# A change to a kernel

A Trainium2 kernel in raw Bass. Each change is traced through the code before it is run; then its result is given, and at the end why.

## The inputs

From the reference program:

~~~python
D_MODEL = 1024
BATCH = 1
SEQ = 2048
DEPTH = 2
CHUNK = 64
MEM_LEN = 256
HEAD_DIM = 64
EPS = 1e-6
A_HEADS = 8
A_KV_HEADS = 2
A_WINDOW = 128
A_WIN_CHUNKS = A_WINDOW // CHUNK
B_HEADS = 8
SB_BLOCK = 128
C_HEADS = 16
C_KV_LATENT = 256
IDX_HEADS = 8
IDX_DIM = 64
C_TOPK_MAX = 256
C_BLOCK = 128
M_HEADS = 4
A_W = A_HEADS * HEAD_DIM
A_KVW = A_KV_HEADS * HEAD_DIM
B_W = B_HEADS * HEAD_DIM
C_W = C_HEADS * HEAD_DIM
M_W = M_HEADS * HEAD_DIM
EVEN_SPLITS = (A_W, A_KVW, A_KVW, A_W, B_W, B_W, B_W, B_W, M_W, M_W)
EVEN_IN = sum(EVEN_SPLITS)
EVEN_OUT = A_W + B_W + M_W
ODD_SPLITS = (C_W, C_KV_LATENT, IDX_HEADS * IDX_DIM, IDX_DIM, IDX_HEADS, C_W, M_W, M_W)
ODD_IN = sum(ODD_SPLITS)
ODD_OUT = C_W + M_W
N_EVEN = (DEPTH + 1) // 2
N_ODD = DEPTH // 2
kernel_name = 'hybrid_swa_stickbreak_dsa_memory_trunk'
_drawn_inputs = setup_inputs
def setup_inputs(seed: int = 0) -> dict:
    key = jax.random.key(seed)
    ks = jax.random.split(key, 20)
    def nrm(k, shape, scale):
        return jax.random.normal(k, shape, jnp.float32) * scale
    return {
        'x': nrm(ks[0], (BATCH, SEQ, D_MODEL), 1.0),
        'mem': nrm(ks[1], (BATCH, MEM_LEN, D_MODEL), 1.0),
        'e_norm': 1.0 + nrm(ks[2], (N_EVEN, D_MODEL), 0.02),
        'e_w_in': nrm(ks[3], (N_EVEN, D_MODEL, EVEN_IN), D_MODEL ** -0.5),
        'e_sinks': nrm(ks[4], (N_EVEN, A_HEADS), 0.5),
        'e_mem_norm': 1.0 + nrm(ks[5], (N_EVEN, D_MODEL), 0.02),
        'e_w_mem_kv': nrm(ks[6], (N_EVEN, D_MODEL, 2 * M_W), D_MODEL ** -0.5),
        'e_w_out': nrm(ks[7], (N_EVEN, EVEN_OUT, D_MODEL), EVEN_OUT ** -0.5),
        'o_norm': 1.0 + nrm(ks[8], (N_ODD, D_MODEL), 0.02),
        'o_w_in': nrm(ks[9], (N_ODD, D_MODEL, ODD_IN), D_MODEL ** -0.5),
        'o_kv_norm': 1.0 + nrm(ks[10], (N_ODD, C_KV_LATENT), 0.02),
        'o_w_uk': nrm(ks[11], (N_ODD, C_KV_LATENT, C_HEADS, HEAD_DIM), C_KV_LATENT ** -0.5),
        'o_w_uv': nrm(ks[12], (N_ODD, C_KV_LATENT, C_HEADS, HEAD_DIM), C_KV_LATENT ** -0.5),
        'o_mem_norm': 1.0 + nrm(ks[13], (N_ODD, D_MODEL), 0.02),
        'o_w_mem_kv': nrm(ks[14], (N_ODD, D_MODEL, 2 * M_W), D_MODEL ** -0.5),
        'o_w_out': nrm(ks[15], (N_ODD, ODD_OUT, D_MODEL), ODD_OUT ** -0.5),
        'final_norm': 1.0 + nrm(ks[16], (D_MODEL,), 0.02),
    }
def setup_inputs(seed=0):
    import zlib
    import numpy as np
    out = dict(_drawn_inputs(seed))
    spreads = {}
    factors = {'e_sinks': 3.945,
     'e_mem_norm': 5.96,
     'o_kv_norm': 8.0,
     'o_mem_norm': 8.0,
     'final_norm': 2.862}
    for name, (base, spread) in spreads.items():
        noise = np.random.default_rng([zlib.crc32(name.encode()), seed]).standard_normal(out[name].shape)
        drawn = base * np.exp(spread * noise) if base else spread * noise
        out[name] = __import__('jax').numpy.asarray(drawn.astype(out[name].dtype))
    for name, factor in factors.items():
        out[name] = (out[name] * factor).astype(out[name].dtype)
    return out
~~~

## The kernel

This version passes the check below. Parts that the changes do not touch are left out, as marked.

~~~python
from contextlib import ExitStack
import concourse.bass as bass
from concourse import mybir
F32 = mybir.dt.float32
BF16 = mybir.dt.bfloat16
F32R = mybir.dt.float32r
I32 = mybir.dt.int32
U32 = mybir.dt.uint32
U8 = mybir.dt.uint8
ALU = mybir.AluOpType
ACT = mybir.ActivationFunctionType
AX_X = mybir.AxisListType.X
P = 128
S = 2048
D = 1024
NT = S // P
HD = 64
EPS = 1e-6
# ... lines 19 to 21 left out
A_HEADS, B_HEADS, C_HEADS, I_HEADS, M_HEADS = 8, 8, 16, 8, 4
# ... lines 23 to 26 left out
YW = 1280
BANK = 512
# ... lines 29 to 35 left out
HT = S // 2
# ... lines 37 to 41 left out
class Scope:
# ... lines 43 to 48 left out
        self.taken = []
# ... lines 50 to 61 left out
    def sb(self, name, shape, dt=F32, side=None):
        return self.ctx.enter_context(self.nc.sbuf_tensor(self.tag + name, shape, dt, side=side))
    def ps(self, name, shape, dt=F32):
        return self.ctx.enter_context(self.nc.psum_tensor(self.tag + name, shape, dt))
    def sem(self, name):
        self.taken.append(self.ctx.enter_context(self.nc.semaphore(self.tag + name)))
        return self.taken[-1]
    def sems(self, name, n):
        return [self.sem(f"{name}{k}") for k in range(n)]
# ... lines 71 to 90 left out
    c.ident = sc.sb("ident", [P, P])
# ... lines 92 to 141 left out
def norm_rows(nc, c, src, gain, T, W, dstT=None, out=None):
    nt, kt = T // P, W // P
    pairs = nt // 2
    TPB = 4
    with Scope(nc) as sc:
# ... lines 147 to 149 left out
        ss = sc.sb("ss", [P, nt])
        rms = sc.sb("rms", [P, nt])
        rstd = sc.sb("rstd", [P, nt])
        tp = [sc.ps(f"tp{k}", [P, max(W, BANK)]) for k in range(TPB)]
        x_in = sc.sems("x_in", pairs)
        g_in = sc.sem("g_in")
        squared = sc.sem("squared")
        mean_made = sc.sem("mean_made")
        root_made = sc.sem("root_made")
        rstd_made = sc.sem("rstd_made")
        normed = sc.sem("normed")
        turned = sc.sem("turned")
        hi_made = sc.sem("hi_made")
        evacuated = sc.sem("evacuated")
        stored = sc.sem("stored")
        xv = src.rearrange("(t p) d -> p t d", p=P)
        with nc.Block() as block:
            @block.sync
            def _(sp):
# ... lines 169 to 172 left out
                if out is not None:
# ... lines 174 to 176 left out
                    sp.wait_ge(stored, 16 * nt)
            @block.scalar
            def _(act):
                def squares(q):
                    act.wait_ge(x_in[q], 16)
                    for t in range(2 * q, 2 * q + 2):
                        if t >= 2:
                            act.wait_ge(squared, t - 1)
                        nc.scalar.activation(sq[:, t % 2, :], x[:, t, :], ACT.Square, accum_out=ss[:, t:t + 1]
                                             ).then_inc(squared, 1)
                def hi_part(t):
                    act.wait_ge(turned, t + 1)
                    nc.scalar.copy(dstT[0][:, :, t * P:(t + 1) * P],
                                   tp[t % TPB][:, 0:W].rearrange("p (k t) -> p k t", k=kt)).then_inc(hi_made, 1)
                squares(0)
                for q in range(pairs):
                    if q + 1 < pairs:
                        squares(q + 1)
                    act.wait_ge(mean_made, q + 1)
                    nc.scalar.activation(rms[:, 2 * q:2 * q + 2], rms[:, 2 * q:2 * q + 2], ACT.Sqrt
                                         ).then_inc(root_made, 1)
# ... lines 198 to 204 left out
            def _(dve):
                def mean(q):
                    dve.wait_ge(squared, 2 * q + 2)
                    nc.vector.tensor_scalar(rms[:, 2 * q:2 * q + 2], ss[:, 2 * q:2 * q + 2], 1.0 / W, EPS,
                                            ALU.mult, ALU.add).then_inc(mean_made, 1)
                def normalize(t):
                    nc.vector.scalar_tensor_tensor(out=x[:, t, :], in0=x[:, t, :], scalar=rstd[:, t:t + 1],
                                                   in1=g[:], op0=ALU.mult, op1=ALU.mult).then_inc(normed, 1)
                def low_part(t):
                    dve.wait_ge(hi_made, t + 1)
                    at = slice(t * P, (t + 1) * P)
                    nc.vector.tensor_tensor(dstT[1][:, :, at], tp[t % TPB][:, 0:W].rearrange("p (k t) -> p k t", k=kt),
                                            dstT[0][:, :, at].bitcast(F32), ALU.subtract).then_inc(evacuated, 1)
                mean(0)
                for q in range(pairs):
                    dve.wait_ge(root_made, q + 1)
                    nc.vector.reciprocal(rstd[:, 2 * q:2 * q + 2], rms[:, 2 * q:2 * q + 2]).then_inc(rstd_made, 1)
                    dve.wait_ge(rstd_made, q + 1)
                    if q == 0:
                        dve.wait_ge(g_in, 16)
# ... lines 225 to 234 left out
            if dstT is not None:
                @block.tensor
                def _(pe):
                    for t in range(nt):
                        pe.wait_ge(normed, t + 1)
                        if t >= TPB:
                            pe.wait_ge(evacuated, t - TPB + 1)
                        for j in range(kt):
                            last = nc.tensor.transpose(tp[t % TPB][:, j * P:(j + 1) * P],
                                                       x[:, t, j * P:(j + 1) * P], c.ident[:])
                        last.then_inc(turned, 1)
def in_pairs(eng, n, body):
    if n // 2 > 1:
        with eng.Fori(0, n // 2) as i:
            for k in range(2):
                body(i, k)
    elif n // 2 == 1:
        for k in range(2):
            body(0, k)
    if n % 2:
        body(n // 2, 0)
def split_matmuls(nc, out, sta, mov, last):
    n = len(sta)
    for j, ((sh, sl), (mh, ml)) in enumerate(zip(sta, mov)):
        nc.tensor.matmul(out, sh, mh, start=(j == 0), stop=False)
# ... lines 260 to 266 stand in the diff
    TG = 2
    WW = 2 * P
    seg = T // len(srcT[0])
    def tokens(j, t0, n):
        return tuple(part[t0 // seg][:, j, t0 % seg:t0 % seg + n] for part in srcT)
    with Scope(nc) as sc:
        w = [sc.sb(f"w{k}", [P, KT, WW]) for k in range(2)]
        wh = [sc.sb(f"wh{k}", [P, KT, WW], F32R) for k in range(2)]
        wl = [sc.sb(f"wl{k}", [P, KT, WW], F32R) for k in range(2)]
        parts = [sc.sb(f"parts{k}", [P, 2, gw], F32R) for k in range(4)]
# ... lines 277 to 280 left out
        acc = [sc.ps(f"acc{k}", [P, BANK]) for k in range(4)]
        w_in = sc.sems("w_in", 2)
        set_up = sc.sem("set_up")
        w_hi = sc.sem("w_hi")
        w_split = sc.sem("w_split")
        summed = sc.sem("summed")
        used = sc.sem("used")
# ... lines 288 to 294 stand in the diff
        rows_out = sc.sems("rows_out", 2)
        nrow = nt * len(tm_jobs)
        nquad = nrow // TG
        jobs = nfm + len(tm_jobs)
        with nc.Block() as block:
            @block.sync
            def _(sp):
                sp.sem_inc(w_split, 2)
                for t, d in fetch:
                    sp.dma_start(t, d).then_inc(fetched, 16)
                def step(i, k):
                    sp.wait_ge(w_split, i * 2 + k + 1)
                    sp.dma_start(w[k][:, :, 0:P], w_fm[bass.ds(i * 2 + k, 1), :, :, :]
                                 .rearrange("a p k m -> p (a k) m")).then_inc(w_in[k], 16)
                in_pairs(sp, nfm, step)
                for n, (wd, _, width, _) in enumerate(tm_jobs):
                    m = nfm + n
# ... lines 312 to 321 stand in the diff
                    b = (k * ng + g) % 4
                    nc.gpsimd.tensor_tensor(parts[b][:, 1, :], parts[b][:, 1, :].bitcast(F32),
                                            parts[b][:, 0, :].bitcast(F32), ALU.subtract).then_inc(lo_made, 1)
            def weights(eng, ops, low_parts):
                eng.sem_inc(used, 2)
                ops.memset(ready[:], 0.0).then_inc(set_up, 1)
                eng.wait_ge(set_up, 1)
                def split(m, k, round_, width):
                    eng.wait_ge(used, m + 1)
                    eng.wait_ge(w_in[k], round_)
                    ops.tensor_tensor(gate[:], ready[:], ready[:], ALU.add)
                    ops.tensor_copy(wh[k][:, :, 0:width], w[k][:, :, 0:width]).then_inc(w_hi, 1)
                    eng.wait_ge(w_hi, m + 1)
                    ops.tensor_tensor(wl[k][:, :, 0:width], w[k][:, :, 0:width],
                                      wh[k][:, :, 0:width].bitcast(F32), ALU.subtract).then_inc(w_split, 1)
# ... lines 337 to 350 left out
            if beside:
# ... lines 352 to 354 left out
                block.vector(beside)
            else:
                @block.gpsimd
                def _(pool):
                    in_pairs(pool, nfm, low_parts)
                @block.vector
                def _(dve):
                    weights(dve, nc.vector, lambda i, k: None)
# ... lines 363 to 369 stand in the diff
                    pe.wait_ge(w_split, i * 2 + k + 3)
# ... lines 371 to 376 stand in the diff
                                      [tokens(j, g * gw, gw) for j in range(KT)], summed)
                    pe.wait_ge(summed, (i * 2 + k) * ng + ng)
                    pe.sem_inc(used, 1)
                in_pairs(pe, nfm, step)
                pe.wait_ge(raw_made, ng * nfm + 4)
                for n, (_, _, width, _) in enumerate(tm_jobs):
                    m = nfm + n
                    pe.wait_ge(w_split, m + 3)
                    for t in range(nt):
                        r = n * nt + t
                        pe.wait_ge(rowed, r + 1)
                        split_matmuls(nc, acc[r % 4][:, 0:width], [tokens(j, t * P, P) for j in range(KT)],
                                      [(wh[m % 2][:, j, 0:width], wl[m % 2][:, j, 0:width]) for j in range(KT)],
                                      summed)
                    pe.wait_ge(summed, ng * nfm + (n + 1) * nt)
                    pe.sem_inc(used, 1)
            @block.scalar
            def _(act):
                for k in range(4):
                    act.sem_inc(stored[k], 16)
                for k in range(2):
                    act.sem_inc(rows_out[k], 16)
                def store(i, k, g):
                    b = (k * ng + g) % 4
                    r = (i * 2 + k) * ng + g
                    act.wait_ge(lo_made, r + 1)
                    act.dma_start(fm_out[:, bass.ds((i * 2 + k) * P, P), g * gw:(g + 1) * gw].rearrange(
                        "n p t -> p n t"), parts[b][:].bitcast(F32)).then_inc(stored[b], 16)
                def step(i, k):
                    nc.scalar.copy(scale[:, k:k + 1], fm_scale[:, bass.ds(i * 2 + k, 1)]).then_inc(scale_set, 1)
                    act.wait_ge(scale_set, i * 2 + k + 1)
                    for g in range(ng):
                        b = (k * ng + g) % 4
                        act.wait_ge(stored[b], (i * 32 + k * 16 + 16) if ng == 4 else (i * 16 + 16))
                        act.wait_ge(summed, (i * 2 + k) * ng + g + 1)
# ... lines 412 to 418 left out
                for n, (_, od, width, silu) in enumerate(tm_jobs):
                    for t in range(nt):
# ... lines 421 to 424 left out
                        act.wait_ge(summed, ng * nfm + r + 1)
# ... lines 426 to 431 left out
                for k in range(4):
                    uses = len([r for r in range(nfm * ng) if (r // ng % 2 * ng + r % ng) % 4 == k])
                    act.wait_ge(stored[k], 16 * (uses + 1))
# ... lines 435 to 441 left out
        self.ui, self.u, self.a, self.m, self.first, self.last = ui, u, a, m, first, last
# ... lines 443 to 453 left out
def load_head(sp, qs, kh, kl, q_rows, k_rows, arrived, nk):
    for n in range(2):
        half = slice(n * HD, (n + 1) * HD)
        sp.dma_start(qs[half, :].bitcast(F32), q_rows[n]).then_inc(arrived, 16)
        sp.dma_start(kh[half, :].bitcast(F32), k_rows[0]).then_inc(arrived, 16)
        sp.dma_start(kl[half, :].bitcast(F32), k_rows[1]).then_inc(arrived, 16)
# ... lines 460 to 463 left out
def transpose_group(nc, c, t_ps, probs, g, turned):
    for x in range(g.m):
        last = nc.tensor.transpose(t_ps[:, x * P:(x + 1) * P], probs[:, x * P:(x + 1) * P], c.ident[:])
    last.then_inc(turned, 1)
def values_group(nc, o_ps, pT, v, g, vc, fed):
    for x in range(g.m):
        for r in range(0, P, HD):
            last = nc.tensor.matmul(o_ps[r:r + HD, 0:HD], pT[:, x * P + r:x * P + r + HD],
# ... lines 472 to 475 left out
def sparse_attention(nc, c, fm, kc, vc, gc, y, scores):
# ... lines 477 to 479 left out
    NG, LEAD, EXP_LEAD, R, US, BATCH, TB = len(gs), 12, 6, 12, 16, 4, 8
# ... lines 481 to 487 left out
    with Scope(nc) as sc:
# ... lines 489 to 496 left out
        top = sc.sb("top", [P, US])
# ... lines 498 to 503 left out
        t_ps = [sc.ps(f"t{k}", [P, BANK]) for k in range(2)]
        o_ps = [sc.ps(f"o{k}", [P, BANK]) for k in range(2)]
# ... lines 506 to 508 left out
        g_in = sc.sems("g_in", 2)
# ... lines 510 to 515 left out
        turned = sc.sem("turned")
        taken = {"s": sc.sem("taken_s"), "v": sc.sem("taken_v")}
        fed = sc.sem("fed")
        out_made = sc.sem("out_made")
        with nc.Block() as block:
            @block.sync
            def _(sp):
                def load_part(h, x0, x1, arrived):
                    q_row = (FM1["qc"] + h // 2) * P + h % 2 * HD
                    for n in range(2):
                        half = slice(n * HD, (n + 1) * HD)
# ... lines 527 to 532 left out
                def load(h):
                    p = h // 2
                    if h >= 2:
                        sp.wait_ge(scored, (h - 1) * PER_HEAD)
                    if h == 0:
                        load_part(0, 0, EARLY, early_in)
                        load_part(0, EARLY, S, head_in[0])
                    else:
                        load_part(h, 0, S, head_in[h % 2])
                    if h % 2 == 0:
                        if p >= 2:
                            sp.wait_ge(fed, (p - 1) * 2 * PER_HEAD)
                        sp.dma_start(v[p % 2][:], token_view(vc, p * P, P)).then_inc(v_in[p % 2], 16)
                        if p >= 2:
                            sp.wait_ge(y_stored[p % 2], p // 2 * 16)
                        sp.dma_start(gt[p % 2][:], token_view(gc, p * P, P)).then_inc(g_in[p % 2], 16)
# ... lines 549 to 559 left out
            def _(pe):
# ... lines 561 to 574 left out
                def turn(n):
                    pe.wait_ge(exp_made, n + 1)
                    if n >= 2:
                        pe.wait_ge(taken[who[n - 2]], nth[n - 2])
                    transpose_group(nc, c, t_ps[n % 2], probs[n % R], gs[n], turned)
                def feed(n):
# ... lines 581 to 587 left out
                    x0 = slot[g.ui] * HD
# ... lines 589 to 609 left out
            def _(act):
                def exponential(k):
# ... lines 612 to 619 left out
                    nc.scalar.activation(e, e, ACT.Exp, bias=nmx[:, us:us + 1], scale=slope[2 * u.j + u.hh],
                                         accum_out=rsum[:, us, part:part + 1]).then_inc(exp_made, 1)
# ... lines 622 to 694 left out
def stick_breaking(nc, c, fm, vals, gates, y_dram):
# ... lines 696 to 698 left out
    NG, NU, LEAD, R = len(gs), len(units), 6, 8
# ... lines 700 to 712 left out
        t_ps = [sc.ps(f"t{k}", [P, BANK]) for k in range(2)]
        o_ps = [sc.ps(f"o{k}", [P, BANK]) for k in range(2)]
        head_in = sc.sems("head_in", 2)
        v_in = sc.sems("v_in", 2)
        g_in = sc.sems("g_in", 2)
# ... lines 718 to 726 left out
        turned = sc.sem("turned")
        taken = {"s": sc.sem("taken_s"), "v": sc.sem("taken_v")}
# ... lines 729 to 768 left out
                def turn(i, n):
                    pe.wait_ge(weighed, i * NG + n + 1 + R)
                    w = who[n - 2]
                    pe.wait_ge(taken[w], i * per_step[w] + (nth[n - 2] if n >= 2 else 0) + 1)
                    transpose_group(nc, c, t_ps[n % 2], beta[n % R], gs[n], turned)
# ... lines 774 to 882 left out
def short_attention(nc, c, sets):
    HS = 4
    W = 2 * P
    NS = len(sets)
    NQ = NS * NT
    NP = 2 * NQ
    LEAD, R, US = 4, 4, 4
    per = 2 * NT
    with Scope(nc) as sc:
# ... lines 892 to 911 left out
        t_ps = [sc.ps(f"t{k}", [P, BANK]) for k in range(2)]
        o_ps = [sc.ps(f"o{k}", [P, BANK]) for k in range(2)]
# ... lines 914 to 916 left out
        g_in = sc.sems("g_in", NS)
# ... lines 918 to 922 left out
        turned = sc.sem("turned")
# ... lines 924 to 932 left out
        with nc.Block() as block:
# ... lines 934 to 936 left out
                def load(si):
                    t, d = si % NB, sets[si]
                    if si >= NB:
                        sp.wait_ge(scored, (si - NB + 1) * per)
                    for x, (hi, lo) in enumerate(d.k):
                        nk = hi.shape[-1]
                        for half in range(2):
                            rows = slice(half * HD, half * HD + HD)
                            for to, rd in ((kh[t], hi), (kl[t], lo)):
                                sp.dma_start(to[rows, x * nk:(x + 1) * nk].bitcast(F32), rd
                                             ).then_inc(first_in[si], 16)
                                counts[si][0] += 16
                    for a in range(2):
                        cols = slice(a * HT, a * HT + HT)
                        for x in range(HS):
                            for half in range(2):
                                sp.dma_start(q[t][half * HD:half * HD + HD, x, cols].bitcast(F32),
                                             d.q[x][half][:, cols]).then_inc((rest_in if a else first_in)[si], 16)
                                counts[si][a] += 16
                        if a == 0:
                            if si >= NB:
                                sp.wait_ge(fed, (si - NB + 1) * per)
                                sp.wait_ge(y_stored[si - NB], 32)
                            sp.dma_start(v[t][:, 0:d.v.shape[1] * d.v.shape[2]].rearrange(
                                "p (b n) -> p b n", b=d.v.shape[1]), d.v).then_inc(v_in[si], 16)
                            sp.dma_start(gt[t][:], d.gate).then_inc(g_in[si], 16)
                def store(si, a):
                    rows = slice(a * NT // 2, (a + 1) * NT // 2)
                    sp.wait_ge(gated, si * NT + (a + 1) * NT // 2)
                    sp.dma_start(sets[si].y[:, rows, :], gt[si % NB][:, rows, :]).then_inc(y_stored[si], 16)
# ... lines 967 to 1005 left out
                def turn(p):
                    n, j, si, b = where(p)
                    m = sets[si].keys(b)[1]
                    pe.wait_ge(exp_made, p + 1)
                    if p >= 2:
                        pe.wait_ge(taken_v if j else taken_s, p // 2)
                    for x in range(2):
                        for k in range(m):
                            at = x * W + k * P
                            last = nc.tensor.transpose(t_ps[j][:, at:at + P], probs[p % R][:, at:at + P], c.ident[:])
                    last.then_inc(turned, 1)
# ... lines 1017 to 1053 left out
            def _(act):
                def exponential(p):
# ... lines 1056 to 1064 left out
                    for x in range(2):
                        h = 2 * j + x
                        last = nc.scalar.activation(probs[p % R][:, x * W:x * W + w],
                                                    s_ps[n % 2][:, j * BANK + x * W:j * BANK + x * W + w], ACT.Exp,
                                                    bias=nmx[:, us, h:h + 1], scale=d.scales[h],
                                                    accum_out=rsum[:, us, h:h + 1])
# ... lines 1071 to 1139 left out
def index_scores(nc, c, fm, scores):
# ... lines 1141 to 1146 left out
    with Scope(nc) as sc:
# ... lines 1148 to 1156 left out
        w_in = sc.sem("w_in")
# ... lines 1158 to 1162 left out
        added = sc.sem("added")
        with nc.Block() as block:
# ... lines 1165 to 1181 left out
            def _(pe):
                pe.sem_inc(clipped, 4)
                pe.wait_ge(w_sum, 1)
                for t in range(NT):
                    last = nc.tensor.transpose(s_ps[0][:, t * I_HEADS:(t + 1) * I_HEADS],
# ... lines 1187 to 1190 left out
                with pe.Fori(0, steps) as i:
                    for ui, (j, hh, b, a, m) in enumerate(units):
# ... lines 1193 to 1195 left out
                        for x, wd in chunks(m * P, BANK):
                            last = score_group(nc, s_ps[ui % 4][:, x:x + wd], qs[hh], kh, kl, b, a * P + x, wd)
# ... lines 1198 to 1207 left out
            def _(dve):
# ... lines 1209 to 1218 left out
                with dve.Fori(0, steps) as i:
                    for ui, (j, hh, b, a, m) in enumerate(units):
                        dst = scores(b)[:, a * P:(a + m) * P]
# ... lines 1222 to 1227 left out
class Search:
# ... lines 1229 to 1255 left out
    def bits(self, dve, first, last):
        v, ch, counted, PER, NB = self.nc.vector, self.ch, self.counted, self.PER, self.NB
        with dve.Fori(first, last) as i:
# ... lines 1259 to 1261 left out
            for n in range(NB):
# ... lines 1263 to 1265 left out
                v.tensor_scalar(self.junk[n % 2][:, 0:(b + 1) * P], self.scores(b),
                                self.thr[:, n:n + 1].bitcast(F32), None, ALU.is_ge, ALU.add,
                                accum_out=self.cnt[:, n:n + 1]).then_inc(counted, 1)
# ... lines 1269 to 1274 left out
def select_keys(nc, search, scores, neg_dist):
    B0, NB = search.B0, search.NB
    with Scope(nc) as sc:
# ... lines 1278 to 1282 left out
        with nc.Block() as block:
            @block.vector
            def _(dve):
# ... lines 1286 to 1292 left out
                def stages(n):
# ... lines 1294 to 1296 left out
                    def count():
                        v.tensor_scalar(search.junk[n % 2][:, 0:L], sc_b, t, None, ALU.is_gt, ALU.add,
                                        accum_out=search.cnt[:, n:n + 1])
# ... lines 1300 to 1308 left out
                    def leave():
                        return v.scalar_tensor_tensor(out=rk, in0=sc_b, scalar=t, in1=ev,
                                                      op0=ALU.is_le, op1=ALU.subtract)
                    def bias():
                        return v.scalar_tensor_tensor(out=sc_b, in0=rk, scalar=MASKED, in1=neg_dist[:, S - L:S],
                                                      op0=ALU.mult, op1=ALU.add)
                    return [count, rank_equal, take, leave, bias]
                done = 0
                for n in range(0, NB, 2):
                    for pair in zip(stages(n), stages(n + 1)):
                        for stage in pair:
                            if done >= 2:
# ... lines 1321 to 1445 stand in the diff
    with Scope(nc) as sc:
        memT = [sc.sb(f"memT{n}", [P, D // P, MEM], F32R) for n in range(2)]
        norm_rows(nc, c, mem, gain, MEM, D, dstT=memT)
        project(nc, [[t] for t in memT], D // P, MEM, w_fm, 2, c.fm_one, km, [(w_v, vm, 2 * P, False)])
def token_view(d, col, w):
    return d.rearrange("(t p) n -> p t n", p=P)[:, :, bass.ds(col, w)]
def memory_heads(fm, km, vm, gm, y, ycol):
# ... lines 1453 to 1463 left out
def trunk(nc, a, out):
    def dram(name, shape):
        return nc.dram_tensor(name, shape, F32, kind="Internal").ap()
    def parts(name, shape):
        return dram(name, (2,) + shape)
    x, mem = a["x"][0], a["mem"][0]
    fm0, fm1 = parts("fm0", (NFM * P, S)), parts("fm1", (NFM * P, S))
    va, ga = dram("va", (S, P)), dram("ga", (S, A_HEADS * HD))
    vb, gb = dram("vb", (S, B_HEADS * HD)), dram("gb", (S, B_HEADS * HD))
    gm0, gm1 = dram("gm0", (S, M_HEADS * HD)), dram("gm1", (S, M_HEADS * HD))
    km0, km1 = parts("km0", (MEM, MEM)), parts("km1", (MEM, MEM))
# ... lines 1475 to 1481 stand in the diff
        return [(w[:, c0 + a:c0 + a + n], od[:, a:a + n], n, silu) for a, n in chunks(width, 2 * P)]
    with Scope(nc) as top:
        c = make_constants(nc, top, a["e_sinks"])
        memory_kv(nc, c, mem, a["e_mem_norm"], a["e_mem_k"], a["e_w_mem_kv"][0][:, MEM:2 * MEM], km0, vm0)
        memory_kv(nc, c, mem, a["o_mem_norm"], a["o_mem_k"], a["o_w_mem_kv"][0][:, MEM:2 * MEM], km1, vm1)
        with Scope(nc) as sc:
            hT = [sc.sb(f"hT{n}", [P, D // P, S], F32R) for n in range(2)]
            norm_rows(nc, c, x, a["e_norm"], S, D, dstT=hT)
            w = a["e_w_in"][0]
            project(nc, [[t] for t in hT], D // P, S, a["e_fm"], NFM, c.fm_scale0, fm0,
                    wide(w, 640, va, 128) + wide(w, 768, ga, 512, True) + wide(w, 2304, vb, 512)
                    + wide(w, 2816, gb, 512, True) + wide(w, 3584, gm0, 256, True))
# ... lines 1494 to 1509 stand in the diff
                o = P * (b * (b + 1) // 2)
                return all_scores[:, o:o + (b + 1) * P]
            index_scores(nc, c, fm1, scores)
            with Scope(nc) as sel:
                search = Search(nc, sel, scores)
                def rest(half, beside, fetch=()):
                    at = slice(half * HT, (half + 1) * HT)
                    project(nc, [[t] for t in hT], D // P, HT, a["o_fm"][QC:NFM], NFM - QC, scale[:, QC:NFM],
                            fm1[:, QC * P:NFM * P, at],
                            wide(w, 1024, ckv[at, :], LAT) + wide(w, 1864, gc[at, :], 1024, True)
                            + wide(w, 3144, gm1[at, :], 256, True), beside=beside, fetch=fetch)
# ... lines 1521 to 1524 left out
                rest(1, lambda dve: search.bits(dve, BITS1, BITS2),
                     fetch=[(t[:].bitcast(F32), d) for t, d in zip(hT, late_dram)])
                early.close()
                with Scope(nc) as part:
                    cT = [part.sb(f"cT{k}", [P, LAT // P, S], F32R) for k in range(2)]
                    norm_rows(nc, c, ckv, a["o_kv_norm"], S, LAT, dstT=cT)
                    uv = a["o_w_uv"][0].rearrange("l h d -> l (h d)")
                    project(nc, [[t] for t in cT], LAT // P, S, a["o_uk"], 8, c.fm_one, kc, wide(uv, 0, vc, 1024),
                            beside=lambda dve: search.bits(dve, BITS2, 32))
                short_attention(nc, c, [memory_heads(fm1, km1, vm1, gm1, y1, C_HEADS * HD)])
                with Scope(nc) as part:
                    neg_dist = part.sb("neg_dist", [P, S])
# ... lines 1537 to 1544 stand in the diff
def kernel(**inputs):
    import numpy as _np
    import concourse.bacc as _bacc
    from concourse import mybir as _mybir
    from concourse.bass_utils import run_bass_kernel_spmd as _run
    nc = _bacc.Bacc("TRN2", target_bir_lowering=False, num_devices=1)
# ... lines 1551 to 1563 left out
~~~

## The check

Each version is built for the chip and then run in the instruction-level simulator with its race detector on. The run must end, and the outputs must be finite and agree with the reference within bounds. A version can fail by a data race, a semaphore race, a deadlock, NaN or inf, wrong values, a read of memory that it has not written, or a refusal by the build. The simulator fills memory that was never written with NaN and refuses most reads of bytes that still belong to an earlier tile. The race detector takes semaphore waits and drains, with what follows from them, as order. Queue order serves between TensorE's matmuls and transposes, except in the row-tile case below; on another engine it does not order a compute instruction's write after an earlier compute instruction's read, whatever the distance. It also counts as data races, when nothing orders them, two engines on one PSUM bank and 32-partition quadrant, reads included; two matmuls from different row tiles of one tiling mode into one bank and quadrant; and two Pool instructions in which different Q7 cores both read or both write the same 16 partitions, the cores being counted from each operand's start partition. A wait on an engine's compute instruction covers its earlier compute instructions. Most reads of SBUF or PSUM bytes last written under another tensor's name are refused, padding included.

## Change 1, to the kernel above

~~~diff
--- before.py
+++ after.py
@@ -260,7 +260,7 @@
         nc.tensor.matmul(out, sh, ml, start=False, stop=False)
         ins = nc.tensor.matmul(out, sl, mh, start=False, stop=(j == n - 1))
     ins.then_inc(last, 1)
-def project(nc, srcT, KT, T, w_fm, nfm, fm_scale, fm_out, tm_jobs, beside=None, keep=(), fetch=()):
+def project(nc, srcT, KT, T, w_fm, nfm, fm_scale, fm_out, tm_jobs, beside=None, fetch=(), fetched_from=0):
     gw = min(BANK, T)
     ng = T // gw
     nt = T // P
@@ -288,7 +288,6 @@
         scale_set = sc.sem("scale_set")
         raw_made = sc.sem("raw_made")
         lo_made = sc.sem("lo_made")
-        kept = sc.sem("kept")
         fetched = sc.sem("fetched")
         stored = sc.sems("stored", 4)
         rowed = sc.sem("rowed")
@@ -312,10 +311,6 @@
                     sp.wait_ge(w_split, m + 1)
                     sp.dma_start(w[m % 2][:, :, 0:width], wd.rearrange("(k p) n -> p k n", p=P)
                                  ).then_inc(w_in[m % 2], 16)
-                for d, t in keep:
-                    sp.dma_start(d, t).then_inc(kept, 16)
-                if keep:
-                    sp.wait_ge(kept, 16 * len(keep))
             def low_parts(i, k):
                 for g in range(ng):
                     nc.gpsimd.wait_ge(raw_made, (i * 2 + k) * ng + g + 5)
@@ -363,7 +358,7 @@
             @block.tensor
             def _(pe):
                 pe.sem_inc(raw_made, 4)
-                if fetch:
+                if fetch and not fetched_from:
                     pe.wait_ge(fetched, 16 * len(fetch))
                 pe.sem_inc(rowed, 4)
                 def step(i, k):
@@ -371,6 +366,8 @@
                     for g in range(ng):
                         r = (i * 2 + k) * ng + g
                         bank = (k * ng + g) % 4
+                        if fetch and fetched_from and g * gw == fetched_from:
+                            pe.wait_ge(fetched, 16 * len(fetch))
                         pe.wait_ge(raw_made, r + 1)
                         split_matmuls(nc, acc[bank][:, 0:gw],
                                       [(wh[k][:, j, 0:P], wl[k][:, j, 0:P]) for j in range(KT)],
@@ -1321,125 +1318,236 @@
                                 dve.wait_ge(link, done - 1)
                             stage().then_inc(link, 1)
                             done += 1
-def out_project(nc, c, y_dram, w_out, resid, dst):
-    KY = YW // P
-    half = NT // 2
-    WS = 4
+def out_project(nc, c, y_dram, w_out, resid, gain, h_dst=None, early=None, late_dram=None, out=None):
+    KY, KD = YW // P, D // P
+    XN = 1 if early else 2
     with Scope(nc) as sc:
-        w = [sc.sb(f"w{k}", [P, D]) for k in range(WS)]
         wh = sc.sb("wh", [P, KY, D], F32R)
         wl = sc.sb("wl", [P, KY, D], F32R)
+        g = sc.sb("g", [P, D])
         y = [sc.sb(f"y{k}", [P, YW]) for k in range(2)]
-        x = [sc.sb(f"x{k}", [P, D]) for k in range(2)]
-        h = [sc.sb(f"h{k}", [P, D]) for k in range(2)]
+        h = [sc.sb(f"h{k}", [P, D]) for k in range(3)]
+        xn = [sc.sb(f"xn{k}", [P, D]) for k in range(XN)]
         yTh = [sc.sb(f"yTh{k}", [P, YW], F32R) for k in range(2)]
         yTl = [sc.sb(f"yTl{k}", [P, YW], F32R) for k in range(2)]
+        ss = sc.sb("ss", [P, NT])
+        rms = sc.sb("rms", [P, NT])
+        rstd = sc.sb("rstd", [P, NT])
+        if early:
+            stage = [sc.sb(f"stage{k}", [P, KD, P], F32R) for k in range(2)]
         t_ps = sc.ps("t", [P, 3 * BANK])
         o_ps = [sc.ps(f"o{k}", [P, D]) for k in range(2)]
-        w_in = sc.sems("w_in", WS)
+        w_in = sc.sems("w_in", KY)
         w_hi = sc.sem("w_hi")
         w_split = sc.sem("w_split")
-        hi_made = sc.sem("hi_made")
+        g_in = sc.sem("g_in")
         y_in = sc.sems("y_in", 2)
-        x_in = sc.sems("x_in", 2)
-        turned = sc.sem("turned")
-        taken = sc.sem("taken")
+        x_in = sc.sems("x_in", 3)
+        y_turned = sc.sem("y_turned")
+        y_hi = sc.sem("y_hi")
+        y_taken = sc.sem("y_taken")
         summed = sc.sem("summed")
         added = sc.sem("added")
-        stored = sc.sems("stored", 2)
+        squared = sc.sem("squared")
+        mean_made = sc.sem("mean_made")
+        root_made = sc.sem("root_made")
+        rstd_made = sc.sem("rstd_made")
+        normed = sc.sem("normed")
+        x_turned = sc.sem("x_turned")
+        x_hi = sc.sem("x_hi")
+        x_taken = sc.sem("x_taken")
+        h_stored = sc.sems("h_stored", 3)
+        late_stored = sc.sem("late_stored")
+        out_stored = sc.sems("out_stored", 2)
+        raw = [*h, xn[0]]
+        def turned_parts(n):
+            if n < NT // 2:
+                return [t[:, :, n * P:(n + 1) * P] for t in early]
+            return [t[:] for t in stage]
         with nc.Block() as block:
             @block.sync
             def _(sp):
-                sp.sem_inc(w_split, WS)
-                def load(n, k, d, to, arrived):
-                    sp.dma_start(to[k][:], d[bass.ds(n * P, P), :]).then_inc(arrived[k], 16)
-                def store(n, k):
-                    sp.dma_start(dst[bass.ds(n * P, P), :], h[k][:]).then_inc(stored[k], 16)
-                for k in range(2):
-                    load(k, k, y_dram, y, y_in)
-                    load(k, k, resid, x, x_in)
+                def load_y(n):
+                    sp.dma_start(y[n % 2][:], y_dram[n * P:(n + 1) * P, :]).then_inc(y_in[n % 2], 16)
+                def load_x(n):
+                    sp.dma_start(h[n % 3][:], resid[n * P:(n + 1) * P, :]).then_inc(x_in[n % 3], 16)
+                def store_late(n):
+                    if early and n >= NT // 2:
+                        sp.wait_ge(x_taken, n + 1)
+                        at = slice((n - NT // 2) * P, (n - NT // 2 + 1) * P)
+                        for t, d in zip(stage, late_dram):
+                            sp.dma_start(d[:, :, at], t[:].bitcast(F32)).then_inc(late_stored, 16)
+                load_y(0)
                 for j in range(KY):
-                    sp.wait_ge(w_split, j + 1)
-                    sp.dma_start(w[j % WS][:], w_out[j * P:(j + 1) * P, :]).then_inc(w_in[j % WS], 16)
-                with sp.Fori(0, half - 1) as i:
+                    if j >= len(raw):
+                        sp.wait_ge(w_split, j - len(raw) + 1)
+                    sp.dma_start(raw[j % len(raw)][:], w_out[j * P:(j + 1) * P, :]).then_inc(w_in[j], 16)
+                    if j == 1:
+                        load_y(1)
+                sp.wait_ge(w_split, KY)
+                load_x(0)
+                sp.dma_start(g[:], gain.broadcast_to([P, D])).then_inc(g_in, 16)
+                load_x(1)
+                for n in range(NT):
+                    if n + 2 < NT:
+                        sp.wait_ge(y_turned, n + 1)
+                        load_y(n + 2)
+                    if n >= 1:
+                        sp.wait_ge(normed, n)
+                        if h_dst is not None:
+                            sp.wait_ge(h_stored[(n - 1) % 3], (n - 1) // 3 * 16 + 16)
+                        if n + 2 < NT:
+                            load_x(n + 2)
+                        if out is not None:
+                            sp.dma_start(out[(n - 1) * P:n * P, :], xn[(n - 1) % XN][:]
+                                         ).then_inc(out_stored[(n - 1) % 2], 16)
+                        store_late(n - 1)
+                    elif n + 2 < NT:
+                        load_x(n + 2)
+                    if h_dst is not None:
+                        sp.wait_ge(added, n + 1)
+                        sp.dma_start(h_dst[n * P:(n + 1) * P, :], h[n % 3][:]).then_inc(h_stored[n % 3], 16)
+                n = NT - 1
+                if out is not None:
+                    sp.wait_ge(normed, NT)
+                    sp.dma_start(out[n * P:(n + 1) * P, :], xn[n % XN][:]).then_inc(out_stored[n % 2], 16)
                     for k in range(2):
-                        n = i * 2 + k + 2
-                        sp.wait_ge(turned, n + 1)
-                        load(n, k, y_dram, y, y_in)
-                        sp.wait_ge(added, n + 1)
-                        load(n, k, resid, x, x_in)
-                        store(n - 2, k)
-                for k in range(2):
-                    sp.wait_ge(added, NT + k + 1)
-                    store(NT - 2 + k, k)
-                    sp.wait_ge(stored[k], 16 * (half + 1))
+                        sp.wait_ge(out_stored[k], NT // 2 * 16)
+                if early:
+                    store_late(n)
+                    sp.wait_ge(late_stored, NT * 16)
+                if h_dst is not None:
+                    for k in range(3):
+                        sp.wait_ge(h_stored[k], (NT - k + 2) // 3 * 16)
             @block.tensor
             def _(pe):
-                pe.sem_inc(turned, 2)
-                pe.sem_inc(taken, 1)
-                def turn(i, k):
-                    pe.wait_ge(y_in[k], i * 16 + 16)
-                    pe.wait_ge(taken, i * 2 + k + 1)
+                def turn_y(n):
+                    pe.wait_ge(y_in[n % 2], n // 2 * 16 + 16)
+                    if n >= 1:
+                        pe.wait_ge(y_taken, n)
+                    if early and n >= 3:
+                        pe.wait_ge(x_taken, n - 2)
                     for j in range(KY):
-                        last = nc.tensor.transpose(t_ps[:, j * P:(j + 1) * P], y[k][:, j * P:(j + 1) * P], c.ident[:])
-                    last.then_inc(turned, 1)
-                def product(i, k):
-                    pe.wait_ge(taken, i * 2 + k + 2)
-                    pe.wait_ge(added, i * 2 + k + 1)
-                    sta = [(yTh[k][:, j * P:(j + 1) * P], yTl[k][:, j * P:(j + 1) * P]) for j in range(KY)]
-                    for x0 in range(0, D, BANK):
-                        split_matmuls(nc, o_ps[k][:, x0:x0 + BANK], sta,
-                                      [(wh[:, j, x0:x0 + BANK], wl[:, j, x0:x0 + BANK]) for j in range(KY)], summed)
-                turn(0, 0)
-                pe.wait_ge(w_split, KY + WS)
-                with pe.Fori(0, half - 1) as i:
-                    turn(i, 1)
-                    product(i, 0)
-                    turn(i + 1, 0)
-                    product(i, 1)
-                turn(half - 1, 1)
-                product(half - 1, 0)
-                product(half - 1, 1)
+                        last = nc.tensor.transpose(t_ps[:, j * P:(j + 1) * P], y[n % 2][:, j * P:(j + 1) * P],
+                                                   c.ident[:])
+                    last.then_inc(y_turned, 1)
+                def turn_x(n):
+                    pe.wait_ge(normed, n + 1)
+                    pe.wait_ge(y_taken, min(n + 3, NT))
+                    if n >= 1:
+                        pe.wait_ge(x_taken, n)
+                    for j in range(KD):
+                        last = nc.tensor.transpose(t_ps[:, j * P:(j + 1) * P], xn[n % XN][:, j * P:(j + 1) * P],
+                                                   c.ident[:])
+                    last.then_inc(x_turned, 1)
+                def product(n, half):
+                    x0 = half * BANK
+                    if half == 0:
+                        pe.wait_ge(y_taken, n + 1)
+                        if n >= 2:
+                            pe.wait_ge(added, n - 1)
+                    o = o_ps[n % 2][:, x0:x0 + BANK]
+                    for j in range(KY):
+                        if n == 0 and half == 0:
+                            pe.wait_ge(w_split, j + 1)
+                        th, tl = (t[n % 2][:, j * P:(j + 1) * P] for t in (yTh, yTl))
+                        mh, ml = (t[:, j, x0:x0 + BANK] for t in (wh, wl))
+                        nc.tensor.matmul(o, th, mh, start=(j == 0), stop=False)
+                        nc.tensor.matmul(o, th, ml, start=False, stop=False)
+                        last = nc.tensor.matmul(o, tl, mh, start=False, stop=(j == KY - 1))
+                    last.then_inc(summed, 1)
+                turn_y(0)
+                for n in range(NT):
+                    if n + 1 < NT:
+                        turn_y(n + 1)
+                    product(n, 0)
+                    if early and n >= 1:
+                        turn_x(n - 1)
+                    product(n, 1)
+                if early:
+                    turn_x(NT - 1)
             @block.scalar
             def _(act):
-                act.sem_inc(summed, 4)
-                for j in range(KY):
-                    act.wait_ge(w_in[j % WS], 16 * (j // WS + 1))
-                    nc.scalar.copy(wh[:, j, :], w[j % WS][:]).then_inc(w_hi, 1)
-                with act.Fori(0, half) as i:
-                    for k in range(2):
-                        n = i * 2 + k
-                        act.wait_ge(summed, n * 2 + 2)
-                        act.wait_ge(turned, n + 3)
-                        nc.scalar.copy(yTh[k][:], t_ps[:, 0:YW]).then_inc(hi_made, 1)
+                def weights_hi(j):
+                    act.wait_ge(w_in[j], 16)
+                    nc.scalar.copy(wh[:, j, :], raw[j % len(raw)][:]).then_inc(w_hi, 1)
+                def y_hi_part(n):
+                    act.wait_ge(y_turned, n + 1)
+                    if n >= 2:
+                        act.wait_ge(summed, 2 * (n - 1))
+                    nc.scalar.copy(yTh[n % 2][:], t_ps[:, 0:YW]).then_inc(y_hi, 1)
+                def square(n):
+                    act.wait_ge(added, n + 1)
+                    if early and n >= 1:
+                        act.wait_ge(x_turned, n)
+                    if out is not None and n >= 2:
+                        act.wait_ge(out_stored[n % 2], n // 2 * 16)
+                    nc.scalar.activation(xn[n % XN][:], h[n % 3][:], ACT.Square, accum_out=ss[:, n:n + 1]
+                                         ).then_inc(squared, 1)
+                def root(n):
+                    act.wait_ge(mean_made, n + 1)
+                    nc.scalar.activation(rms[:, n:n + 1], rms[:, n:n + 1], ACT.Sqrt).then_inc(root_made, 1)
+                def x_hi_part(n):
+                    act.wait_ge(x_turned, n + 1)
+                    if n > NT // 2:
+                        act.wait_ge(late_stored, (n - NT // 2) * 32)
+                    nc.scalar.copy(turned_parts(n)[0], t_ps[:, 0:D].rearrange("p (k t) -> p k t", k=KD)
+                                   ).then_inc(x_hi, 1)
+                weights_hi(0)
+                y_hi_part(0)
+                for j in range(1, KY):
+                    weights_hi(j)
+                for n in range(NT + 1):
+                    if n + 1 < NT:
+                        y_hi_part(n + 1)
+                    if n >= 1:
+                        square(n - 1)
+                        root(n - 1)
+                        if early:
+                            x_hi_part(n - 1)
             @block.vector
             def _(dve):
-                dve.sem_inc(added, 2)
-                for k in range(2):
-                    dve.sem_inc(stored[k], 16)
-                for j in range(KY):
+                def weights_lo(j):
                     dve.wait_ge(w_hi, j + 1)
-                    nc.vector.tensor_tensor(wl[:, j, :], w[j % WS][:], wh[:, j, :].bitcast(F32), ALU.subtract
+                    nc.vector.tensor_tensor(wl[:, j, :], raw[j % len(raw)][:], wh[:, j, :].bitcast(F32), ALU.subtract
                                             ).then_inc(w_split, 1)
-                def low_part(i, k):
-                    dve.wait_ge(hi_made, i * 2 + k + 1)
-                    nc.vector.tensor_tensor(yTl[k][:], t_ps[:, 0:YW], yTh[k][:].bitcast(F32), ALU.subtract
-                                            ).then_inc(taken, 1)
-                def residual(i, k):
-                    n = i * 2 + k
-                    dve.wait_ge(summed, n * 2 + 6)
-                    dve.wait_ge(x_in[k], i * 16 + 16)
-                    dve.wait_ge(stored[k], i * 16 + 16)
-                    nc.vector.tensor_tensor(h[k][:], o_ps[k][:], x[k][:], ALU.add).then_inc(added, 1)
-                low_part(0, 0)
-                with dve.Fori(0, half - 1) as i:
-                    low_part(i, 1)
-                    residual(i, 0)
-                    low_part(i + 1, 0)
-                    residual(i, 1)
-                low_part(half - 1, 1)
-                residual(half - 1, 0)
-                residual(half - 1, 1)
+                def y_low_part(n):
+                    dve.wait_ge(y_hi, n + 1)
+                    nc.vector.tensor_tensor(yTl[n % 2][:], t_ps[:, 0:YW], yTh[n % 2][:].bitcast(F32), ALU.subtract
+                                            ).then_inc(y_taken, 1)
+                def residual(n):
+                    dve.wait_ge(summed, 2 * n + 2)
+                    dve.wait_ge(x_in[n % 3], n // 3 * 16 + 16)
+                    nc.vector.tensor_tensor(h[n % 3][:], o_ps[n % 2][:], h[n % 3][:], ALU.add).then_inc(added, 1)
+                def normalize(n):
+                    dve.wait_ge(squared, n + 1)
+                    nc.vector.tensor_scalar(rms[:, n:n + 1], ss[:, n:n + 1], 1.0 / D, EPS, ALU.mult, ALU.add
+                                            ).then_inc(mean_made, 1)
+                    dve.wait_ge(root_made, n + 1)
+                    nc.vector.reciprocal(rstd[:, n:n + 1], rms[:, n:n + 1]).then_inc(rstd_made, 1)
+                    dve.wait_ge(rstd_made, n + 1)
+                    if n == 0:
+                        dve.wait_ge(g_in, 16)
+                    nc.vector.scalar_tensor_tensor(out=xn[n % XN][:], in0=h[n % 3][:], scalar=rstd[:, n:n + 1],
+                                                   in1=g[:], op0=ALU.mult, op1=ALU.mult).then_inc(normed, 1)
+                def x_low_part(n):
+                    dve.wait_ge(x_hi, n + 1)
+                    hi, lo = turned_parts(n)
+                    nc.vector.tensor_tensor(lo, t_ps[:, 0:D].rearrange("p (k t) -> p k t", k=KD), hi.bitcast(F32),
+                                            ALU.subtract).then_inc(x_taken, 1)
+                weights_lo(0)
+                y_low_part(0)
+                for j in range(1, KY):
+                    weights_lo(j)
+                for n in range(NT + 1):
+                    if n >= 1:
+                        residual(n - 1)
+                    if n + 1 < NT:
+                        y_low_part(n + 1)
+                    if n >= 1:
+                        normalize(n - 1)
+                        if early:
+                            x_low_part(n - 1)
 def head_rows(fm, i, j, hh, tile):
     return [fm[n, bass.ds((i * 2 + j + tile) * P + hh * HD, HD), :] for n in range(2)]
 def memory_kv(nc, c, mem, gain, w_fm, w_v, km, vm):
@@ -1475,7 +1583,7 @@
     vm0, vm1 = dram("vm0", (MEM, MEM)), dram("vm1", (MEM, MEM))
     late_dram = [dram(f"late{k}", (P, D // P, HT)) for k in range(2)]
     y0, y1 = dram("y0", (S, YW)), dram("y1", (S, YW))
-    h1, h2 = dram("h1", (S, D)), dram("h2", (S, D))
+    h1 = dram("h1", (S, D))
     ckv, gc = dram("ckv", (S, LAT)), dram("gc", (S, C_HEADS * HD))
     kc, vc = parts("kc", (C_HEADS * HD, S)), dram("vc", (S, C_HEADS * HD))
     def wide(w, c0, od, width, silu=False):
@@ -1494,16 +1602,14 @@
         short_attention(nc, c, [window_heads(fm0, va, ga, y0, 0), window_heads(fm0, va, ga, y0, 1),
                                 memory_heads(fm0, km0, vm0, gm0, y0, (A_HEADS + B_HEADS) * HD)])
         stick_breaking(nc, c, fm0, vb, gb, y0)
-        out_project(nc, c, y0, a["e_w_out"][0], x, h1)
         w, scale, QC = a["o_w_in"][0], c.fm_scale1, FM1["qc"]
         early = Scope(nc)
         hT = [early.sb(f"hT{k}", [P, D // P, HT], F32R, side="right") for k in range(2)]
+        out_project(nc, c, y0, a["e_w_out"][0], x, a["o_norm"], h_dst=h1, early=hT, late_dram=late_dram)
         with Scope(nc) as sc:
             late = [sc.sb(f"late{k}", [P, D // P, HT], F32R) for k in range(2)]
-            norm_rows(nc, c, h1[0:HT, :], a["o_norm"], HT, D, dstT=hT)
-            norm_rows(nc, c, h1[HT:S, :], a["o_norm"], HT, D, dstT=late)
             project(nc, list(zip(hT, late)), D // P, S, a["o_fm"][0:QC], QC, scale[:, 0:QC], fm1[:, 0:QC * P, :],
-                    [], keep=[(d, t[:].bitcast(F32)) for d, t in zip(late_dram, late)])
+                    [], fetch=[(t[:].bitcast(F32), d) for t, d in zip(late, late_dram)], fetched_from=HT)
         with Scope(nc) as sc:
             all_scores = sc.sb("scores", [P, P * (NT * (NT + 1) // 2)])
             def scores(b):
@@ -1537,8 +1643,7 @@
                     distances(nc, neg_dist, S)
                     select_keys(nc, search, scores, neg_dist)
             sparse_attention(nc, c, fm1, kc, vc, gc, y1, scores)
-        out_project(nc, c, y1, a["o_w_out"][0], h1, h2)
-        norm_rows(nc, c, h2, a["final_norm"].rearrange("(a n) -> a n", a=1), S, D, out=out[0])
+        out_project(nc, c, y1, a["o_w_out"][0], h1, a["final_norm"].rearrange("(a n) -> a n", a=1), out=out[0])
 def tiles(w, starts):
     import numpy as np
     return np.ascontiguousarray(np.stack([w[:, s:s + P].reshape(-1, P, P).transpose(1, 0, 2) for s in starts]))
~~~

### Trace

1. The diff, in order.
- `project`: `keep` and its semaphore `kept` go; `fetched_from` comes. PE waits on `fetched` either at its start or at the group where `g * gw == fetched_from`.
- `out_project`: rewritten and unrolled. It now holds the residual and the RMS norm. `h` has three slots, `xn` one or two, and `raw` reuses them for weights. PSUM is `t_ps` (3 banks) and `o_ps` (2 x 2 banks). With `early` it writes hT, and `stage` goes to `late_dram`; with `out` it stores the output.
- `trunk`: `h2` goes; hT opens before `out_project`; two early norms and the final norm go; `late` is fetched.

2. Does it fit with hT live? Per partition: wh and wl 81920, g 4096, y 10240, h 12288, xn 4096, yTh and yTl 20480, ss/rms/rstd 192, stage 8192, together 141504. hT adds 65536: 207040. The limit is about 224 - 16 = 208 KiB (the Trainium skill, SBUF), leaving about 5,800 for constants. Their lines are left out, but the passing first `norm_rows` bounds them: full hT 131072, x indexed by all 16 tiles 65536, sq 8192, g 4096, statistics 192, total 209088, so constants take at most 3904. Sum at most 210944. PSUM takes 7 of 8 banks. Both fit.

3. Startup weights: `raw` is h0, h1, h2, xn0. Load j=4 into h0 waits `w_split` 1, that is weights_lo(0), which waited for `w_hi` 1. j=9 into h1 waits 6, weights_lo(5). Each `w_in[j]` has one DMA. `load_y(1)` is issued at j=1 and needs nothing. ACT does weights_hi(0), then y_hi_part(0), which needs turn_y(0) and y_in[0]=16. DVE follows with y_low_part(0). No cycle. `load_x(0)` follows `w_split` 10, so every weight read is over. ACT's Square on xn0 waits `added` 1, behind weights_lo(7) on DVE, which is behind ACT's own copy of j=7.

4. Can `t_ps` be overwritten early? PE order: y0, y1, product(0); then y2, product(1,0), x0, product(1,1); y3, product(2,0), x1. turn_y(2) waits `y_taken` 2. turn_x(0) waits `y_taken` min(3,16)=3, covering y2's readers. turn_y(3) waits `y_taken` 3 and `x_taken` 1, covering x0. Middle: turn_y(9) waits x_taken 7, the x6 issued one trip earlier. End: x14 waits y_taken 16 and x_taken 14; x15 waits x_taken 15. ACT and DVE do not read a bank together, since each low part waits for its high part. Closed.

5. Do these waits form a cycle? DVE trip 1 is residual(0), y_low(2), normalize(0), x_low(0). ACT trip 1 is y_hi(2), square(0), root(0), x_hi(0). y_hi(2) needs y_turned 3 and summed 2; turn_y(2) needs y_in[0]=32, and load_y(2) is issued before SP's wait on `added` 1. At SP trip 9, store_late(8) waits x_taken 9, needing turn_x(8), y_taken 11 and thus y10, loaded in trip 8. The following `added` 10 needs product(9,1), which comes after turn_x(8). At trip 15 no y load remains. Everything advances.

6. `o_ps` and yT: product(n,0) waits `added` n-1, which is residual(n-2), for both banks. residual(n) waits summed 2n+2. yTh[n%2] is rewritten after summed 2(n-1), both halves of product(n-2); yTl follows through y_hi. product(0,0) waits for `w_split` j+1 before each weight row. The PSUM page says a `first_mm` clears one bank; each half has its own bank and finishes before the next product there.

7. h slots: load_x(3) in trip 1 waits normed 1 and h_stored[0] 16. Square, normalize and the store have then finished with h0. load_x(15), trip 13, waits normed 13 and h_stored[0] = 12//3*16+16 = 80, five stores: 0,3,6,9,12. Final counts are 18//3=6, 17//3=5 and 16//3=5, matching the tiles. DVE's in-place residual waits for the new DMA, which itself waited for the old DVE read.

8. xn: with one slot, square(n) waits x_turned n, so PE's read and the preceding normalize are over. With two slots, square(2) waits out_stored[0] 16, issued in SP trip 1; square(15) waits 7*16=112, seven odd stores. Final waits of 128 match eight each. normalize waits for squared, and for root_made and rstd_made around the pointer scalar. ss, rms and rstd columns are distinct per tile. `g_in` is waited on at n=0 on DVE, the only reader.

9. Could a semaphore be met by mixed DMAs? The DMA page warns that two in flight on one semaphore fill each other's counts. y_in, x_in, h_stored and out_stored each issue a new DMA only after the earlier count was awaited along the chain. `late_stored` has two in flight, but x_hi(9) waits 32, both; the next pair follows x_taken 10, behind that wait. Final wait 256 = 8 pairs. No partial count is used.

10. Stage contents: tile 8 writes columns 0:128 of late_dram, tile 15 writes 896:1024. x_hi(9) overwrites hi after both stores; lo follows through x_hi. The shapes match the PSUM view [P,8,128]. Tiles 0 to 7 fill all of hT's 1024 columns, under hT's own name.

11. `project`: gw=512, ng=4, seg=1024. Groups 0 and 1 read hT; g=2 equals fetched_from 1024 and waits 32, covering both late DMAs; g=3 follows on PE. The wait repeats harmlessly inside the loop. The `rest(1)` fetch keeps fetched_from=0 and its initial wait, and late_dram is fully written. h1 is fully stored before it becomes the second resid; h2 has no printed reader left.

12. Operand legality: ACT and DVE read PSUM and write SBUF, one PSUM tensor input each; DMAs touch SBUF and DRAM only. The gain broadcast repeats a source, which is allowed; the gains are [1,1024]. Norm arithmetic is 1/1024 mean plus EPS, square root, reciprocal, gain: the same as the removed path.

13. Weighing: no fault was found. The riskiest access is turn_x sharing `t_ps` with turn_y; `pe.wait_ge(y_taken, min(n + 3, NT))` and `pe.wait_ge(x_taken, n - 2)` close it. The remaining doubt is in constants and helper lines left out. The forecast is a pass.

Verdict before the run: it passes the check (chance of passing: 88 in 100).

### Result

The version passed the check. It also gave the right result on a Trainium2 chip.

## Why change 1 passed

A near version was refused by the build:

~~~text
AssertionError: ran out of SBUF while allocating tensor s16_stage1 (dt.float32r[128, 8, 128]); need 4096B, have 2400B (base=161408, top=163808)
  line 1661, in kernel: trunk(nc, aps, out)
  line 1603, in trunk: out_project(nc, c, y0, a["e_w_out"][0], x, a["o_norm"], h_dst=h1, early=hT, late_dram=late_dram)
  line 1336, in out_project: stage = [sc.sb(f"stage{k}", [P, KD, P], F32R) for k in range(2)]
  line 63, in sb: return self.ctx.enter_context(self.nc.sbuf_tensor(self.tag + name, shape, dt, side=side))
~~~

From that version to this one (the hunks that bear on the fault; 8 others are left out):

~~~diff
--- before.py
+++ after.py
@@ -1321,4 +1321,5 @@
 def out_project(nc, c, y_dram, w_out, resid, gain, h_dst=None, early=None, late_dram=None, out=None):
     KY, KD = YW // P, D // P
+    XN = 1 if early else 2
     with Scope(nc) as sc:
         wh = sc.sb("wh", [P, KY, D], F32R)
@@ -1327,5 +1328,5 @@
         y = [sc.sb(f"y{k}", [P, YW]) for k in range(2)]
         h = [sc.sb(f"h{k}", [P, D]) for k in range(3)]
-        xn = [sc.sb(f"xn{k}", [P, D]) for k in range(2)]
+        xn = [sc.sb(f"xn{k}", [P, D]) for k in range(XN)]
         yTh = [sc.sb(f"yTh{k}", [P, YW], F32R) for k in range(2)]
         yTl = [sc.sb(f"yTl{k}", [P, YW], F32R) for k in range(2)]
@@ -1474,9 +1479,9 @@
                 def square(n):
                     act.wait_ge(added, n + 1)
-                    if early and n >= 2:
-                        act.wait_ge(x_turned, n - 1)
+                    if early and n >= 1:
+                        act.wait_ge(x_turned, n)
                     if out is not None and n >= 2:
                         act.wait_ge(out_stored[n % 2], n // 2 * 16)
-                    nc.scalar.activation(xn[n % 2][:], h[n % 3][:], ACT.Square, accum_out=ss[:, n:n + 1]
+                    nc.scalar.activation(xn[n % XN][:], h[n % 3][:], ACT.Square, accum_out=ss[:, n:n + 1]
                                          ).then_inc(squared, 1)
                 def root(n):
~~~

The tight place for this change is SBUF in the first `out_project`, with both `hT` tiles live. The rule, from the message, is that the left-side base plus the new tile must not pass `top`. For `stage1`, base 161408 plus 4096 is 165504, past the top of 163808. Only 2400 B were left, so the near version was 1696 B short.

The near version held two `xn` tiles of 4096 B each. `XN = 1 if early else 2` and `xn = [sc.sb(f"xn{k}", [P, D]) for k in range(XN)]` remove one exactly there. The base before `stage1` becomes 157312 and after it 161408, which leaves 2400 B.

The top agrees with the skill's SBUF size: 163808 plus 65536 for `hT` is 229344, which is 224 KiB less 32 B.

Sharing one `xn` is ordered by `act.wait_ge(x_turned, n)`: Square n overwrites it only after the transposes of tile n-1 have read it. The near version's wait, `x_turned` at n - 1, fitted two slots. With `out`, two slots remain, and `out_stored[n % 2]` guards them.

The trace in hindsight. The forecast was right. Step 2 decided it: its 141504 B for this call recounts correctly, as does 207040 with `hT`. Its ceiling of 3904 B for the constants leaned on left-out lines for the shapes of `x`, `sq` and `g` in `norm_rows`. The message settles that doubt: 161408 less the 141504 B of that version's tiles allocated before `stage1` is 19904, or 3520 beyond a 16 KiB reserve. Step 8 closed the one-slot reuse of `xn` with the right wait. The pass settles step 13's doubt about constants and helper lines for this build.

To carry over. When a fused phase runs beside a long-lived tile on the other side of SBUF, add up every tile in bytes against the remaining top; where a slot is dropped to fit, check that the overwriting engine waits for the last reader of the previous tile.
